# A change to a kernel

A Trainium2 kernel in Tile. Each change is traced through the code before it is run; then its result is given, and at the end why.

## The inputs

From the reference program:

~~~python
D_MODEL = 1024
BATCH = 1
SEQ = 512
DEPTH = 1
CHUNK = 64
CONV_CH = D_MODEL
CONV_WIDTH = 31
SG_WIDTH = D_MODEL
SG_HEADS = 8
SG_HEAD_DIM = SG_WIDTH // SG_HEADS
SG_BLOCK = 128
N_GROUPS = 4
EXPERTS_PER_GROUP = 8
N_EXPERTS = N_GROUPS * EXPERTS_PER_GROUP
TOP_K = 2
D_EXPERT = D_MODEL // 2
EXPERT_BLOCK = 256
IN_COLS = 2 * CONV_CH + 2 * SG_WIDTH + 2 * D_MODEL
EPS = 1e-6
DEPTH_2 = 2
N_META = 16
MIX_WIDTH = D_MODEL
ATTN_WIDTH = MIX_WIDTH // 2
CONV_WIDTH_2 = MIX_WIDTH - ATTN_WIDTH
HEAD_DIM = 64
N_Q_HEADS = ATTN_WIDTH // HEAD_DIM
N_KV_HEADS = 2
GROUP = N_Q_HEADS // N_KV_HEADS
KV_WIDTH = N_KV_HEADS * HEAD_DIM
CONV_GROUPS = 8
CONV_K = 3
WINDOW = 128
BLOCK = 128
LEAD_PAD = BLOCK - N_META
ROPE_THETA = 500000.0
ROT_DIM = HEAD_DIM // 4
D_FF = 4 * D_MODEL
IN_WIDTH = ATTN_WIDTH + 2 * KV_WIDTH + 3 * CONV_WIDTH_2
_drawn_inputs = setup_inputs
def setup_inputs(seed=0):
    out = dict(first_inputs(seed))
    for name, value in second_inputs(seed + 1).items():
        if name != "x":
            out[name + "_2"] = value
    return out
def setup_inputs(seed=0):
    import zlib
    import numpy as np
    out = dict(_drawn_inputs(seed))
    spreads = {}
    factors = {'sg_ln_g': 8.712,
     'b_sg': 18.482,
     'b_router_group': 50.854,
     'b_router_expert': 31.675,
     'sinks_2': 8.0,
     'conv_b': 3.312,
     'conv_ln_g': 5.864,
     'conv_ln_b': 6.898,
     'b_conv_out': 2.813,
     'sg_ln_b': 23.046,
     'b_sg_out': 3.339,
     'b_out': 3.79,
     'norm_ffn_g': 5.009}
    for name, (base, spread) in spreads.items():
        noise = np.random.default_rng([zlib.crc32(name.encode()), seed]).standard_normal(out[name].shape)
        drawn = base * np.exp(spread * noise) if base else spread * noise
        out[name] = __import__('jax').numpy.asarray(drawn.astype(out[name].dtype))
    for name, factor in factors.items():
        out[name] = (out[name] * factor).astype(out[name].dtype)
    return out
~~~

## The kernel

This version passes the check below. Parts that the changes do not touch are left out, as marked.

~~~python
from collections import deque
from contextlib import ExitStack
import numpy as np
import concourse.bacc as _bacc
import concourse.bass as bass
import concourse.tile as tile
from concourse import mybir
from concourse.bass import ds
from concourse.bass_utils import run_bass_kernel_spmd
F32 = mybir.dt.float32
F32R = mybir.dt.float32r
BF16 = mybir.dt.bfloat16
I32 = mybir.dt.int32
AF = mybir.ActivationFunctionType
ALU = mybir.AluOpType
AX = mybir.AxisListType
PSUM = bass.MemoryType.PSUM
D = 1024
KC = 8
T = 512
NT = 4
EPS = 1e-6
TAPS = 31
UNIT = 1024
NE = 32
NSTAT = 2
NHEAVY = 6
KEY = 1024
EARLY = 3
STEP = 0.64
LOWER = 3
class Cols:
    def __init__(self, spec):
        self.at, n = {}, 0
        for name, w in spec:
            self.at[name] = (n, w)
            n += w
        self.n = n
C1 = Cols([
    ("g_mix", 8), ("b_a1", 8), ("b_a2", 8), ("b_u", 8), ("b_ga", 8), ("b_gb", 8),
    ("conv_b", 8), ("cln_g", 8), ("cln_b", 8), ("b_co", 8), ("b_so", 8), ("b_out", 8),
    ("g_ffn", 8), ("g_fin", 8), ("g_sg", 8), ("conv_w", 8 * TAPS),
])
CS = Cols([
    ("ident", 128), ("tri", 128), ("ii", 64), ("eye32", 32), ("iota64", 64), ("iota128", 128), ("iota32", 32),
    ("g4", 4), ("e8", 8), ("sort", 32), ("cap", 32), ("off", 1), ("pid", 1), ("p64", 1),
])
C2 = Cols([("pre", 8), ("post", 8), ("mpre", 8), ("mpost", 8), ("ag", 4), ("cg", 4), ("cw", 12)])
class Stream:
    def __init__(self, nc, raw, parts, ahead):
        self.nc, self.raw, self.parts, self.ahead = nc, raw, parts, ahead
        self.todo, self.ready, self.split = deque(), deque(), 0
        self.late, self.lag = deque(), False
    def plan(self, *sources):
        self.todo.extend((s, True) for s in sources)
    def plan_raw(self, *sources):
        self.todo.extend((s, False) for s in sources)
    def _emit(self):
        nc = self.nc
        src, cut = self.todo.popleft()
        src = src() if callable(src) else src
        w = self.raw.tile([128, UNIT], F32, tag="raw", name="raw")
        nc.sync.dma_start(w, src)
        if not cut:
            self.ready.append((w, None))
            return
        hi = self.parts.tile([128, UNIT], F32R, tag="whi", name="whi")
        lo = self.parts.tile([128, UNIT], F32R, tag="wlo", name="wlo")
        nc.scalar.activation(hi, w, AF.Copy)
        self.late.append((lo, w, hi))
        if not self.lag:
            self.lower()
        self.ready.append((hi, lo))
        self.split += 1
    def lower(self):
        while self.late:
            lo, w, hi = self.late.popleft()
            self.nc.vector.tensor_tensor(lo, w, hi.bitcast(F32), op=ALU.subtract)
    def begin(self, n, parts):
        src, m = [self.todo.popleft()[0] for _ in range(n)], UNIT // parts
        w = [self.raw.tile([128, UNIT], F32, tag="raw", name="raw") for _ in range(n)]
        for _ in range(n):
            self.ready.append((self.parts.tile([128, UNIT], F32R, tag="whi", name="whi"),
                               self.parts.tile([128, UNIT], F32R, tag="wlo", name="wlo")))
            self.split += 1
        pieces = [(i, slice(j * m, j * m + m)) for j in range(parts) for i in range(n)]
        self.cuts = deque((w[i], self.ready[i], s) for i, s in pieces)
        return [lambda i=i, s=s: self.nc.sync.dma_start(w[i][:, s], src[i][:, s]) for i, s in pieces]
    def cut(self, n):
        for _ in range(n):
            w, (hi, lo), s = self.cuts.popleft()
            self.nc.scalar.activation(hi[:, s], w[:, s], AF.Copy)
            self.nc.vector.tensor_tensor(lo[:, s], w[:, s], hi[:, s].bitcast(F32), op=ALU.subtract)
    def get(self, ahead=None):
        self.prefetch(1 + (self.ahead if ahead is None else ahead))
        u = self.ready.popleft()
        if u[1] is not None:
            self.split -= 1
        return u
    def prefetch(self, n):
        while self.todo and (not self.ready or self.split < n and len(self.ready) - self.split < 6):
            self._emit()
class Kernel:
    def __init__(self, tc, a, dbg=None):
        self.tc, self.nc, self.a, self.dbg = tc, tc.nc, a, dbg or {}
        self.bg = deque()
    def run_bg(self, n):
        while n > 0 and self.bg:
            n -= self.bg.popleft()()
    def split(self, hi, lo, src):
        self.nc.scalar.activation(hi, src, AF.Copy)
        self.nc.vector.tensor_tensor(lo, src, hi.bitcast(F32), op=ALU.subtract)
    def mm3(self, out, whi, wlo, xhi, xlo, first, last):
        mm = self.nc.tensor.matmul
        mm(out, whi, xhi, start=first, stop=False)
        mm(out, whi, xlo, start=False, stop=False)
        mm(out, wlo, xhi, start=False, stop=last)
    def dense(self, ps, x, w=None):
        hi, lo = w or self.ws.get()
        for k in range(KC):
            s = slice(k * 128, (k + 1) * 128)
            self.mm3(ps, hi[:, s], lo[:, s], x[k][0], x[k][1], k == 0, k == KC - 1)
    def mm3x(self, out, shi, slo, whi, wlo, first, last):
        mm = self.nc.tensor.matmul
        mm(out, shi, whi, start=first, stop=False)
        mm(out, shi, wlo, start=False, stop=False)
        mm(out, slo, whi, start=False, stop=last)
    def rstd_cols(self, ps, r, tiles, acc, mean):
        nc = self.nc
        for i, (o, n) in enumerate(tiles):
            nc.tensor.matmul(ps[:n, i:i + 1], acc[:, o:o + n], mean, start=True, stop=True)
        for s in self.runs(tiles):
            n = tiles[s.start][1]
            nc.scalar.activation(r[:n, s], ps[:n, s], AF.Sqrt, bias=self.eps[:n])
            nc.vector.reciprocal(r[:n, s], r[:n, s])
    @staticmethod
    def runs(tiles):
        s = 0
        while s < len(tiles):
            e = s
            while e < len(tiles) and tiles[e][1] == tiles[s][1]:
                e += 1
            yield slice(s, e)
            s = e
    def diag(self, out, r, tiles):
        for i, (o, n) in enumerate(tiles):
            self.nc.vector.tensor_scalar(out[:n, o:o + n], self.ident[:n, :n], r[:n, i:i + 1], None, op0=ALU.mult)
    def bcast(self, ps, r, diag, tiles):
        self.diag(diag, r, tiles)
        self.nc.tensor.matmul(ps, self.ones, diag, start=True, stop=True)
    def consts(self, pool):
        nc, a = self.nc, self.a
        self.cs = pool.tile([128, CS.n], F32, name="cs")
        self.ident = self.cst("ident")
        self.ones = pool.tile([128, 128], F32, name="ones")
        nc.vector.memset(self.ones, 1.0)
        self.mean = pool.tile([128, 128], F32, name="mean")
        nc.vector.memset(self.mean, 1.0 / D)
        self.eps = pool.tile([128, 1], F32, name="eps")
        nc.vector.memset(self.eps, EPS)
        self.ones_b = pool.tile([128, 128], BF16, name="ones_b")
        nc.vector.memset(self.ones_b, 1.0)
        self.tri_b = pool.tile([128, 128], BF16, name="tri_b")
        self.cp = pool
        self.c1 = pool.tile([128, C1.n], F32, name="c1")
        self.c2t = pool.tile([128, 2, C2.n], F32, name="c2t")
    def load_consts(self, name, *cols):
        s = slice(*(cols or (None,)))
        self.nc.sync.dma_start(getattr(self, name)[:, s], self.a[name][:, s])
    def cst(self, name, n=None):
        o, w = CS.at[name]
        return self.cs[:, o:o + (n or w)]
    def col(self, name, i):
        o, _ = C1.at[name]
        return self.c1[:, o + i:o + i + 1]
    TT = [(i * 128, 128) for i in range(NT)]
    def chunk(self, name, dt=F32):
        return self.ck.tile([128, T], dt, tag="ck", bufs=39, name=name)
    def bank(self, name, shape=(128, T)):
        return self.ps.tile(list(shape), F32, tag="bank", bufs=8, name=name)
    def block1(self, x1):
        nc, tc, a, ws = self.nc, self.tc, self.a, self.ws
        chunk, bank, col = self.chunk, self.bank, self.col
        tt, ts, stt, act = nc.vector.tensor_tensor, nc.vector.tensor_scalar, nc.vector.scalar_tensor_tensor, nc.scalar.activation
        mm = nc.tensor.matmul
        bg, lanes, due, state = deque(), deque(), [], {"credit": 0.0}
        def spend(us):
            state["credit"] -= us
        def tick(us=STEP):
            state["credit"] = min(state["credit"] + us, 2.0)
            for e in list(due):
                e[0] -= 1
                if e[0] <= 0:
                    due.remove(e)
                    e[1]()
            while (bg or lanes) and state["credit"] > 0:
                work()
        def work():
            if bg:
                us, f = bg.popleft()
            else:
                us, f = lanes[0].popleft()
                if not lanes[0]:
                    lanes.popleft()
                elif len(lanes) > 1:
                    lanes[0], lanes[1] = lanes[1], lanes[0]
            spend(us)
            f()
        held = []
        def lag(hi=None, lo=None, src=None):
            if hi is not None:
                act(hi, src, AF.Copy)
            if held:
                o, i, h = held.pop()
                tt(o, i, h.bitcast(F32), op=ALU.subtract)
            if hi is not None:
                held.append((lo, src, hi))
        def later(steps, f):
            due.append([steps, f])
        def fetch(n):
            ws.lag = True
            ws.prefetch(n)
            ws.lag = False
            spend(1.13 * len(ws.late))
            later(LOWER, ws.lower)
        def products(ps, x, tail=0, ahead=4):
            w = [ws.get(0) for _ in ps]
            steps = [(i, k) for k in range(KC - tail) for i in range(len(ps))] if not tail else \
                [(i, k) for i in range(len(ps)) for k in range(KC - tail)]
            steps += [(i, k) for i in range(len(ps)) for k in range(KC - tail, KC)]
            for i, k in steps:
                s = slice(k * 128, (k + 1) * 128)
                self.mm3(ps[i], w[i][0][:, s], w[i][1][:, s], x[k][0], x[k][1], k == 0, k == KC - 1)
                if (i, k) == (0, KC // 2):
                    fetch(ahead + 1 - len(ps))
                tick()
        with ExitStack() as es:
            rp = es.enter_context(tc.tile_pool(name="rp1", bufs=1, side="right", reuse_waits="tile"))
            def tmp(name, dt=F32):
                return rp.tile([128, T], dt, tag="tmp", bufs=5, name=name)
            def small(name):
                return rp.tile([128, NT], F32, tag="small", bufs=4, name=name)
            act(rp.tile([128, 1], F32, name="soon"), self.eps, AF.Sqrt)
# ... lines 244 to 269 left out
            def rms():
                pr, r = bank("pr"), small("r")
                self.rstd_cols(pr, r, self.TT, acc, self.mean[:, :1])
                diag = tmp("diag")
                self.diag(diag, r, self.TT)
                later(4, lambda: rms_rows(diag))
            def rms_rows(diag):
                pb = bank("pb")
                mm(pb, self.ones, diag, start=True, stop=True)
                act(rsb, pb, AF.Copy)
                act(rp.tile([128, 1], F32, name="early"), self.eps, AF.Sigmoid)
                bg.extend((1.3, lambda c=c: normed(c)) for c in range(KC))
                bg.append(first.pop())
            def normed(c):
                n, hl = tmp("xn"), (chunk("xnh", F32R), chunk("xnl", F32R))
                stt(n, x1[c], col("g_mix", c), rsb, op0=ALU.mult, op1=ALU.mult)
                lag(*hl, n)
                xn.append(hl)
                if c == KC - 1:
                    lag()
            wst = rp.tile([128, 8, 128], F32, name="wst")
            rows = {}
            ones_r = rp.tile([2, 128], F32R, name="ones_r")
# ... lines 293 to 295 left out
            def padded(name):
                return rp.tile([128, T + ypad], F32, tag="A", bufs=KC, name=name)
            def tap(c, i):
                s = A[c][:, i:i + T]
                w = self.c1[:, C1.at["conv_w"][0] + c * TAPS + i:][:, :1]
                if i == 0:
                    act(y[c], s, AF.Identity, bias=col("conv_b", c), scale=w)
                else:
                    stt(y[c], s, w, y[c], op0=ALU.mult, op1=ALU.add)
            done, yn = [], []
            def sum_y(c):
                done.append(c)
                if "sums" in state:
                    later(2, cn_mean)
            def sums():
                state["sums"] = 0
                for _ in done:
                    later(2, cn_mean)
            def cn_mean():
                n = state["sums"]
                if n == 0:
                    state["mu"] = bank("mu")
                mm(state["mu"], self.mean, y[done[n]], start=n == 0, stop=n == KC - 1)
                state["sums"] += 1
                if n == KC - 1:
                    bg.extend((0.6, lambda c=c: cn_sub(c)) for c in range(KC))
            def cn_sub(c):
                tt(y[c], y[c], state["mu"], op=ALU.subtract)
                sq = tmp("sq")
                act(sq, y[c], AF.Square)
                sqs.append(sq)
                if c > 1:
                    sum_sq()
                if c == KC - 1:
                    sum_sq()
                    later(1, cn_rstd)
            sqs = deque()
            def sum_sq():
                spend(0.6)
                first = sqs.popleft() if "acc" not in state else state["acc"]
                if "acc" not in state:
                    state["acc"] = tmp("acc2")
                tt(state["acc"], first, sqs.popleft(), op=ALU.add)
            def cn_rstd():
                pr, r = bank("pr"), small("r")
                self.rstd_cols(pr, r, self.TT, state["acc"], self.mean[:, :1])
                diag = tmp("diag")
                self.diag(diag, r, self.TT)
                later(4, lambda: cn_rows(diag))
            def cn_rows(diag):
                state["r"] = bank("pb")
                mm(state["r"], self.ones, diag, start=True, stop=True)
                for f in [(1.3, lambda c=c: cn_out(c)) for c in range(KC)]:
                    bg.append(f)
            def cn_out(c):
                tt(y[c], y[c], state["r"], op=ALU.mult)
                act(y[c], y[c], AF.Silu, bias=col("cln_b", c), scale=col("cln_g", c))
                yn.append((chunk("yh", F32R), chunk("yl", F32R)))
                lag(*yn[c], y[c])
                if c == KC - 1:
                    lag()
            def taps(c):
                lanes.append(deque([(0.66 if i else 0.05, lambda i=i: tap(c, i)) for i in range(TAPS)]
                                   + [(0.0, lambda: sum_y(c))]))
            def gate_a(c, p2):
                sg = tmp("sg")
                act(sg, p2, AF.Sigmoid, bias=col("b_a2", c))
                return sg
            def gated(c, p1, sg):
                A[c] = padded("A")
                nc.gpsimd.memset(A[c][:, :ypad], 0.0)
                stt(A[c][:, ypad:], p1, col("b_a1", c), sg, op0=ALU.add, op1=ALU.mult)
            def scaled(p):
                t = tmp("t")
                tt(t, p, rsb, op=ALU.mult)
                return t
# ... lines 372 to 382 left out
                    def early(c=c, p2=p2, p1=p1):
                        sg = gate_a(c, scaled(p2))
                        bg.appendleft((1.3, lambda: late(c, p1, sg)))
                    def late(c, p1, sg):
                        gated(c, scaled(p1), sg)
                        taps(c)
# ... lines 389 to 404 left out
                        def row(i, n=1):
                            return bass.AP(tensor=a["rows"].tensor, offset=a["rows"].offset + i * D + h * T, ap=[[0, n], [1, T]])
# ... lines 407 to 418 left out
            st = rp.tile([128, NT, 2, 6], F32, name="st")
# ... lines 420 to 439 left out
            def v_stats(t):
                for h in range(2):
                    nc.vector.bn_stats(st[:, t, h], v[t][h])
            mv = rp.tile([128, NT, 2], F32, name="mv")
            sd, nm = small("sd"), small("nm")
            def v_scale():
                for t in range(NT):
                    nc.vector.bn_aggr(mv[:, t], st[:, t])
                act(sd, mv[:, :, 1], AF.Sqrt, bias=self.eps)
                nc.vector.reciprocal(sd, sd)
                stt(nm, mv[:, :, 0], -1.0, sd, op0=ALU.mult, op1=ALU.mult)
            def v_norm(t):
                for h in range(2):
                    act(v[t][h], v[t][h], AF.Identity, bias=nm[:, t:t + 1], scale=sd[:, t:t + 1])
            def sg_bias():
                for h in range(2):
                    pw = bank("pw")
                    mm(pw[0:1], self.ones[:, 0:1], wst[:, 4 * h:4 * h + 4].rearrange("p h q -> p (h q)"), start=True, stop=True)
                    act(rows[2, h][0:1], pw[0:1], AF.Copy)
            sgb = [chunk("sgb") for _ in range(2)]
            def sg_rows(i):
                pw = bank("pw")
                for h in range(4):
                    o = slice(h * 128, h * 128 + 128)
                    mm(pw[:, o], rows[1, i][:, o], rows[2, i][:, o], start=True, stop=True)
                act(sgb[i], pw, AF.Copy)
# ... lines 466 to 485 left out
            def head(h):
                p, sv = bank("psg"), tmp("sv")
                for t in range(NT):
                    mm(p[:, t * 128:(t + 1) * 128], v[t][h // 4][:, (h % 4) * 128:(h % 4) * 128 + 128],
                       wst[:, h, :], start=True, stop=True)
                spend(1.9 - 0.85)
                stt(sv.rearrange("p (t q) -> p t q", t=NT), p.rearrange("p (t q) -> p t q", t=NT), col("g_sg", h),
                    sgb[h // 4][:, None, (h % 4) * 128:(h % 4) * 128 + 128].to_broadcast([128, NT, 128]),
                    op0=ALU.mult, op1=ALU.add)
                tt(sv, sv, u[h], op=ALU.mult)
                s[h] = chunk("sh", F32R), chunk("sl", F32R)
                lag(*s[h], sv)
            mixb = []
            def gate_b(c):
                p = bank("p")
                products([p], xn)
                mixb.append(chunk("gb") if c < 6 else padded("gb")[:, :T])
                act(mixb[c], p, AF.Sigmoid, bias=col("b_gb", c))
            def sg_out(c):
                p = bank("p")
                products([p], s)
                spend(0.66)
                stt(mixb[c], p, col("b_so", c), mixb[c], op0=ALU.add, op1=ALU.mult)
# ... lines 509 to 529 left out
            def conv_out(c, p):
                stt(ga[c], p, col("b_co", c), ga[c], op0=ALU.add, op1=ALU.mult)
                tt(mixb[c], mixb[c], ga[c], op=ALU.add)
                mix.append((chunk("mh", F32R), chunk("ml", F32R)))
                self.split(*mix[c], mixb[c])
# ... lines 535 to 542 left out
    def mixed(self, x1, mix, rp, rt):
        nc = self.nc
        wr = rp.tile([128, KC, 4 + NE], F32, name="wr")
# ... lines 546 to 551 left out
        tok = rt.tile([128, NT, D], F32, name="tok")
        pl = [self.bank("pl") for _ in range(NT)]
        def tokens(c):
            for t in range(NT):
                nc.tensor.matmul(pl[t][:, :4 + NE], hg[c][:, t * 128:(t + 1) * 128], wr[:, c, :],
                                 start=c == 0, stop=c == KC - 1)
            p = self.bank("pt")
            for t in range(NT):
                nc.tensor.transpose(p[:, t * 128:(t + 1) * 128], hg[c][:, t * 128:(t + 1) * 128], self.ident)
            nc.scalar.activation(tok[:, :, c * 128:(c + 1) * 128], p.rearrange("p (t f) -> p t f", t=NT), AF.Copy)
        for c in range(KC):
# ... lines 563 to 574 left out
            if c == KC - 2:
                nc.scalar.activation(rp.tile([128, 1], F32, name="warm"), self.eps, AF.Sqrt)
        tokens(KC - 1)
        return acc, tok, pl
    def warm(self, n):
        p = self.bank("warm")
        for _ in range(n):
            self.nc.tensor.matmul(p.rearrange("p (a b) -> p a b", a=4), self.ones_b,
                                  self.ones_b[:, None, :].to_broadcast([128, 4, 128]), start=True, stop=True)
    def router(self, acc, tok, pl, rp):
        nc, a = self.nc, self.a
        V, tt = nc.vector, nc.vector.tensor_tensor
        def new(name, *shape, dt=F32, pool=None):
            return (pool or rp).tile([128] + list(shape), dt, name=name)
        def keep(name, *shape, dt=F32):
            return new(name, *shape, dt=dt, pool=self.cp)
        def first(name, vals, m, iota, n):
            e = new(name + "_e", NT, n)
            tt(e, vals, m[:, :, None].to_broadcast([128, NT, n]), op=ALU.is_equal)
            io = iota[:, None, :].to_broadcast([128, NT, n])
            tt(e, e, io, op=ALU.mult)
            i = new(name + "_i", NT)
            V.tensor_reduce(i, e, op=ALU.min, axis=AX.X)
            o = new(name + "_o", NT, n)
            tt(o, io, i[:, :, None].to_broadcast([128, NT, n]), op=ALU.is_equal)
            return o
# ... lines 601 to 605 left out
        L = new("L", NT, n)
# ... lines 607 to 614 left out
        def lower(h):
            for t in range(NT):
                hl[t][h] = self.chunk("hl", F32R)
                V.scalar_tensor_tensor(hl[t][h], tok[:, t, h * 512:h * 512 + 512], r[:, t:t + 1],
                                       hh[t][h].bitcast(F32), op0=ALU.mult, op1=ALU.subtract)
# ... lines 620 to 635 left out
        A = []
# ... lines 637 to 640 left out
        A = [t.rearrange("p t g e -> p t (g e)") for t in A]
# ... lines 642 to 680 left out
        def order():
            ck = new("ck", NE)
            V.scalar_tensor_tensor(ck, cnt, float(NE), self.cst("sort"), op0=ALU.mult, op1=ALU.add)
            for i in range(2):
                g = gt[i].rearrange("p (a b) -> p a b", b=NE)
                tt(g, ck[:, None, :].to_broadcast([128, 16, NE]),
                   ck[:, i * 16:i * 16 + 16, None].to_broadcast([128, 16, NE]), op=ALU.is_gt)
                V.tensor_reduce(pos[:, i * 16:i * 16 + 16], g, op=ALU.add, axis=AX.X)
            pc = new("pc", 1)
            V.scalar_tensor_tensor(junk, pos, 1.0, self.cst("eye32"), op0=ALU.mult, op1=ALU.mult, accum_out=pc)
            V.tensor_scalar(pc, pc, self.cst("off"), None, op0=ALU.add)
            V.tensor_scalar(perm, self.cst("iota64"), pc, None, op0=ALU.is_equal)
# ... lines 693 to 705 left out
        def placed():
            pp = self.bank("pp")
            for t in range(NT):
                nc.tensor.matmul(pp[:, t * 64:(t + 1) * 64], self.rwT[:64, t * 128:(t + 1) * 128], perm[:64],
                                 start=True, stop=True)
            self.rwp = keep("rwp", NT, 64)
            nc.scalar.activation(self.rwp, pp[:, :256].rearrange("p (t e) -> p t e", e=64), AF.Copy)
# ... lines 713 to 728 left out
        def keys_rows(i):
            pb, kb = self.bank("pb"), self.chunk("keyb")
            nc.tensor.matmul(pb, self.ones, kd[i], start=True, stop=True)
            nc.scalar.activation(kb, pb, AF.Copy)
            self.keyb.append(kb)
        def overs():
            pn = self.bank("pn")
            nc.tensor.matmul(pn[:, :NE], cc[:NE].to_broadcast([NE, 128]), perm[:NE, :NE], start=True, stop=True)
            over, self.nov, self.oov = new("over", NE), keep("nov", NE), keep("oov", NE)
            tt(over, pn[:, :NE], self.cst("cap"), op=ALU.subtract)
            V.tensor_scalar(self.nov, over, 0.0, None, op0=ALU.is_gt)
            for i in range(1, 4):
                V.scalar_tensor_tensor(self.nov, over, float(128 * i), self.nov, op0=ALU.is_gt, op1=ALU.add)
            self.ntot = keep("ntot", 1, dt=I32)
            with nc.allow_low_precision(reason="a small count"):
                V.tensor_reduce(self.ntot, self.nov, op=ALU.add, axis=AX.X)
        def starts(i):
            g = gt[i].rearrange("p (a b) -> p a b", b=NE)
            tt(g, self.cst("iota32")[:, None, :].to_broadcast([128, 16, NE]),
               self.cst("iota32")[:, i * 16:i * 16 + 16, None].to_broadcast([128, 16, NE]), op=ALU.is_lt)
            tt(g, g, self.nov[:, None, :].to_broadcast([128, 16, NE]), op=ALU.mult)
            V.tensor_reduce(self.oov[:, i * 16:i * 16 + 16], g, op=ALU.add, axis=AX.X)
        def begin():
            self.xg, self.onehot = {}, {}
            self.setup(0)
            self.warm(8)
            lower(0)
            lower(1)
            self.gather(0, 0, 1, 2, 3)
            order()
            weights()
            self.gather(0, 4, 5)
            self.gather(0, 6, 7)
        return begin, [order_pe, placed, keys, lambda: keys_rows(0), lambda: keys_rows(1), overs, lambda: starts(0), lambda: starts(1)]
    @staticmethod
    def places():
        heavies = [[p] for p in range(NSTAT, NSTAT + NHEAVY)]
        lights = [[p, p + 1] for p in range(NSTAT + NHEAVY, NE, 2)]
        groups, n = [[list(range(NSTAT))]], 0
        while heavies or lights:
            if heavies and (n % 3 < 2 or len(lights) < 2):
                groups.append([heavies.pop(0)] + ([lights.pop(0)] if lights else []))
            else:
                groups.append([lights.pop(0) for _ in range(min(2, len(lights)))])
            n += 1
        return groups
    @staticmethod
    def steps(groups):
        out, due = [], None
        for g, blocks in enumerate(groups):
            for b, ps in enumerate(blocks):
                for q in range(len(ps)):
                    out.append(("gu", g, b, q))
                    if due and q == 0:
                        out.append(due)
                due = ("down", g, b, 0)
        return out + [due]
# ... lines 786 to 788 left out
        def src(p, j):
            def get():
                if p < NSTAT:
                    return we[p, j]
                if p not in state:
                    state[p] = nc.sync.value_load(self.eoi[0:1, p:p + 1], min_val=0, max_val=NE - 1)
                return we[ds(state[p], 1), j].rearrange("o p n -> (o p) n")
            return get
# ... lines 797 to 802 left out
    def setup(self, g):
        blocks, table = self.groups[g], self.rwp if g else self.rw
        nb = len(blocks)
        P = []
# ... lines 807 to 834 left out
    def experts(self, x1, rp, rest):
# ... lines 836 to 839 left out
        def setup_weights(g):
            table = self.rwp if g else self.rw
            pw = self.bank("pw")
            for b, ps in enumerate(groups[g]):
                m = 128 // len(ps)
                for q, p in enumerate(ps):
                    for t in range(NT):
                        mm(pw[q * m:q * m + m, b:b + 1], onehot[g][t][:, b * 128 + q * m:b * 128 + q * m + m].bitcast(F32),
                           table[:, t, NE + p:NE + p + 1], start=t == 0, stop=t == NT - 1)
            wsl[g] = rp.tile([128, 2], F32, tag="wsl", bufs=4, name="wsl")
            V.tensor_copy(wsl[g][:, :len(groups[g])], pw[:, :len(groups[g])])
# ... lines 851 to 886 left out
        def to_tokens(g, b):
            ps = groups[g][b]
            base = rp.tile([128, 1], F32, tag="base", bufs=2, name="base")
            V.tensor_scalar(base, self.cst("pid" if len(ps) == 1 else "p64"), float(ps[0] * KEY), None, op0=ALU.add)
            pt = self.chunk("PT", F32R)
            V.tensor_scalar(pt, self.keyb[0], base, None, op0=ALU.is_equal)
            V.scalar_tensor_tensor(pt, self.keyb[1], base, pt.bitcast(F32), op0=ALU.is_equal, op1=ALU.add)
            return pt
        def down(g, b):
# ... lines 896 to 908 left out
            for h in range(2):
                yh = rp.tile([128, T], F32R, tag="y", bufs=12, name="yh")
                yl = rp.tile([128, T], F32R, tag="y", bufs=12, name="yl")
# ... lines 912 to 915 left out
        def combine(batch, c):
            pc = self.bank("pc")
            last = len(batch) - 1
            for n, (ys, pt) in enumerate(batch):
                yh, yl = ys[c // 4]
                s = slice((c % 4) * 128, (c % 4) * 128 + 128)
                mm(pc, yh[:, s], pt, start=n == 0, stop=False)
                mm(pc, yl[:, s], pt, start=False, stop=n == last)
            V.tensor_tensor(x1[c], x1[c], pc, op=ALU.add)
        class Spread:
            def __init__(self):
                self.pieces, self.left, self.credit = deque(), 1, 0.0
            def put(self, pieces, slots, wait):
                self.pieces.extend(pieces)
                self.left, self.credit, self.wait = slots, 0.0, wait
            def slot(self, n=1):
                if self.pieces:
                    self.left -= n
                    self.wait -= n
                    if self.wait < 0:
                        self.credit += n * len(self.pieces) / max(self.left + n, 1)
                        self.run(int(self.credit + 1e-6))
            def run(self, n):
                for _ in range(min(n, len(self.pieces))):
                    self.credit -= 1
                    self.pieces.popleft()()
        gathers, combines = Spread(), Spread()
        def slot(n=1):
            gathers.slot(n)
            combines.slot(n)
        def later(batch):
            if batch:
                combines.run(99)
                combines.put([lambda c=c: combine(batch, c) for c in range(KC)], 32, 4)
# ... lines 950 to 980 left out
            def fill(j):
                if j == 1 and prev:
                    hidden(*prev)
                if rest and (n_gu or j in (3, 5, 7)) and j > 1:
                    rest.popleft()()
                slot()
            prev = (g, b, q) + gu(g, b, q, fill)
            n_gu += 1
    def overflow(self, x1, rp):
# ... lines 990 to 992 left out
        ctr = rp.tile([128, 1], F32, name="ctr")
        V.memset(ctr, 0.0)
        n = nc.values_load(self.ntot[0:1, 0:1], min_val=0, max_val=NE + 16)
        with tc.For_i(0, n, 1):
            def new(name, *shape, dt=F32):
                return rp.tile([128] + list(shape), dt, name=name)
# ... lines 999 to 1039 left out
            def weights(j, h):
                w = self.chunk("ow")
                nc.sync.dma_start(w, self.a["we"][ds(e, 1), j].rearrange("o p n -> (o p) n")[:, h * 512:h * 512 + 512])
                return w
# ... lines 1044 to 1064 left out
            PT = self.chunk("oPT")
# ... lines 1066 to 1074 left out
    NM = 16
    N2 = 528
    MID = 272
    T2 = ([(0, 16), (16, 128), (144, 128)], [(272, 128), (400, 128)])
    def chunk2(self, name, dt=F32):
        return self.c2.tile([128, self.N2], dt, tag="c2", bufs=42, name=name)
    def pair(self, name):
        return self.p2.tile([128, 2, 512], F32, tag="mm", bufs=3, name=name)
    def b2(self, name):
        return self.p2.tile([128, 512], F32, tag="b", bufs=2, name=name)
    def half(self, meta, hf):
        return slice(self.MID, self.N2) if hf else slice(0 if meta else self.NM, self.MID)
    def tiles2(self, meta, hf):
        return self.T2[hf][(0 if meta or hf else 1):]
    def cols2(self, meta):
        return slice(0 if meta else self.NM, self.N2)
    def whole(self, ps, meta):
        if meta:
            n = self.N2 // 2
            return ps[:, :, :n], lambda t: t.rearrange("p (a n) -> p a n", a=2)
        return ps[:, 0], lambda t: t[:, self.NM:]
    def products(self, units, outs, x, hook=None, order=range(KC)):
        mm = self.nc.tensor.matmul
        for n, k in enumerate(order):
            if hook:
                hook(n)
            s = slice(k * 128, (k + 1) * 128)
            for (hi, lo), parts in zip(units, outs):
                for i, (w, xi) in enumerate(((hi, 0), (hi, 1), (lo, 0))):
                    for o, cols in parts:
                        mm(o, w[:, s], x[k][xi][:, cols], start=n == 0 and i == 0, stop=n == KC - 1 and i == 2)
    def parts(self, ps, meta):
        if not meta:
            return [(ps[:, 0], slice(self.NM, self.N2))]
        h = self.N2 // 2
        return [(ps[:, i, :h], slice(i * h, i * h + h)) for i in range(2)]
    def dense2(self, x, meta=True, hook=None):
        u, ps = self.ws.get(), self.pair("p")
        self.products([u], [self.parts(ps, meta)], x, hook)
        return self.whole(ps, meta)
    class Maker:
        def __init__(self, order, *stages):
            self.order, self.stages, self.n = list(order), stages, 0
        def step(self):
            for j, f in enumerate(self.stages):
                if 0 <= self.n - j < len(self.order):
                    f(self.order[self.n - j])
            self.n += 1
        def until(self, k):
            if k in self.order:
                while self.n < self.order.index(k) + len(self.stages):
                    self.step()
# ... lines 1127 to 1133 left out
                def hook(n, hf=hf, i=i):
                    if not hf:
                        return
                    at = i * KC + n - late
                    if at == 4:
                        chain.stats(0)
                    if at == 8:
                        chain.spread(0)
                    if at in (12, 15, 18, 21):
                        makers[0].step()
# ... lines 1144 to 1153 left out
            def hook(n):
                if hf == 0:
                    if n == 1:
                        chain.stats(1)
                    if n == 4:
                        chain.spread(1)
                    makers[n > 4].step()
                else:
                    makers[1].step()
                    if n == 7:
                        self.ws.prefetch(1)
                makers[hf].until(order[n])
# ... lines 1166 to 1169 left out
    class Chain:
        def __init__(self, k, mean, meta, cols=None):
            self.k, self.mean, self.meta, self.cols = k, mean, meta, cols
            self.acc = [k.c2.tile([128, k.MID], F32, tag="acc", bufs=4, name="acc") for _ in range(2)]
            self.started = [False] * 2
            self.pb, self.d = [None] * 2, [None] * 2
        def view(self, hf):
            c = self.k.half(self.meta, hf)
            o = hf * self.k.MID
            return self.acc[hf][:, c.start - o:c.stop - o]
        def add(self, hf, src):
            nc, k = self.k.nc, self.k
            v = self.view(hf)
            if not self.started[hf]:
                self.started[hf] = True
                nc.scalar.activation(v, src, AF.Square)
                return
            sq = k.c2.tile([128, k.MID], F32, tag="sq", bufs=2, name="sq")
            s = sq[:, :v.shape[-1]]
            nc.scalar.activation(s, src, AF.Square)
            nc.vector.tensor_tensor(v, v, s, op=ALU.add)
        def stats(self, hf):
# ... lines 1192 to 1194 left out
            pr, r = k.b2("pr"), k.c2.tile([128, 4], F32, tag="r", bufs=6, name="r")
# ... lines 1196 to 1209 left out
        def diag(self, hf, r, tiles):
            k, nc = self.k, self.k.nc
            self.d[hf] = d = k.c2.tile([128, k.MID], F32, tag="d", bufs=2, name="d")
            for i, (o, n) in enumerate(tiles):
                o -= hf * k.MID
                nc.vector.tensor_scalar(d[:n, o:o + n], k.ident[:n, :n], r[:n, i:i + 1], None, op0=ALU.mult)
        def spread(self, hf):
            k, nc = self.k, self.k.nc
            pb, d = k.b2("pb"), self.d[hf]
            s = 0 if hf else k.NM
            w = k.half(True, hf).stop - hf * k.MID
            nc.tensor.matmul(pb[:, s:w], k.ones, d[:, s:w], start=True, stop=True)
            if self.meta and not hf:
                nc.tensor.matmul(pb[:, :s], k.ones[:s], d[:s, :s], start=True, stop=True)
            c = k.half(self.meta, hf)
            self.pb[hf] = pb[:, c.start - hf * k.MID:c.stop - hf * k.MID]
        @staticmethod
        def squares(k, r, meta):
            out, o = [], 0 if meta else 1
            for n in (3 - o, 2):
                t = k.c2.tile([128, 4], F32, tag="pw", bufs=4, name="pw")
                k.nc.vector.tensor_tensor(t[:, :n], r[:, o:o + n], r[:, o:o + n], op=ALU.mult)
                out.append((r[:, o:o + n], t))
                o += n
            return out
        def powers(self):
            k, nc = self.k, self.k.nc
            out = []
            for hf in range(2):
# ... lines 1239 to 1241 left out
                t = [k.c2.tile([128, 4], F32, tag="pw", bufs=4, name="pw") for _ in range(2)]
# ... lines 1243 to 1250 left out
    def col2(self, l, name, i):
        o, _ = C2.at[name]
        return self.c2t[:, l, o + i:o + i + 1]
    def scaled_hi(self, hl, h, gain, cols):
        self.nc.scalar.activation(hl[0][:, cols], h[:, cols], AF.Copy, scale=gain)
    def scaled_lo(self, hl, h, gain, cols):
        self.nc.vector.scalar_tensor_tensor(hl[1][:, cols], h[:, cols], gain, hl[0][:, cols].bitcast(F32),
                                            op0=ALU.mult, op1=ALU.subtract)
    def hl2(self, name):
        return self.chunk2(name + "h", F32R), self.chunk2(name + "l", F32R)
    def block2(self, h, out):
        nc, a = self.nc, self.a
        V = nc.vector
# ... lines 1264 to 1266 left out
        ALL = slice(0, N2)
# ... lines 1268 to 1270 left out
        m512 = self.c2.tile([128, 1], F32, name="m512")
        V.memset(m512, 1.0 / 512)
        tab = self.c2.tile([128, 2, N2], F32, name="tab")
        nc.sync.dma_start(tab, a["rope"])
        rot = self.c2.tile([128, 128], F32, name="rot")
        nc.sync.dma_start(rot, a["rot"])
        nsnk = self.c2.tile([128, 2, 4, 2], F32, name="nsnk")
# ... lines 1278 to 1281 left out
        gg = self.c2.tile([128, KC], F32, name="gg")
# ... lines 1283 to 1299 left out
        def first(c):
            hl = self.hl2("a")
            act(hl[0][:, NM:], x2[c], AF.Copy, scale=gg[:, c:c + 1])
            stt(hl[1][:, NM:], x2[c], gg[:, c:c + 1], hl[0][:, NM:].bitcast(F32), op0=ALU.mult, op1=ALU.subtract)
            self.scaled_hi(hl, h[c], self.col2(0, "pre", c), slice(0, NM))
            self.scaled_lo(hl, h[c], self.col2(0, "pre", c), slice(0, NM))
            aa.append(hl)
            if c:
                squares(c - 1)
# ... lines 1309 to 1317 left out
        msk, ident_b = self.c2.tile([128, 256], BF16, name="msk"), self.c2.tile([128, 128], BF16, name="ident_b")
# ... lines 1319 to 1321 left out
        def factors():
            pr, r = self.b2("pr"), self.c2.tile([128, 3, 5], F32, name="rf")
# ... lines 1324 to 1343 left out
        def spread(chain, name):
            R = self.chunk2(name)
            for hf in range(2):
                chain.spread(hf)
                act(R[:, self.half(chain.meta, hf)], chain.pb[hf], AF.Copy)
            return R
        for l in range(2):
# ... lines 1351 to 1355 left out
            def residual(c):
                stt(x2[c], x2[c], self.col("g_fin", c), state["Rx"][:, NM:], op0=ALU.mult, op1=ALU.mult)
            def norm():
                if l == 0:
                    state["chains"], r = factors()
                else:
                    pre.stats(0)
                    pre.stats(1)
                    state["chains"] = [pre]
                    r = self.c2.tile([128, 5], F32, name="r5")
                    V.tensor_copy(r[:, :3], pre.r[0][:, :3])
                    V.tensor_copy(r[:, 3:], pre.r[1][:, :2])
                state["cols"] = Kernel.Chain.squares(self, r, meta)
            def norm_rows():
                state["R"] = spread(state["chains"][0], "R")
                tables()
            def norm_rest():
                if l == 0:
                    state["Rx"] = spread(state["chains"][1], "Rx")
                    later.extend([lambda c=c: residual(c) for c in range(KC)])
            def tables():
                R = state["R"]
                state["rr"], state["cr"], state["sr"] = (self.chunk2(n) for n in ("rr", "cr", "sr"))
                tt(state["rr"], R, R, op=ALU.mult)
                tt(state["cr"], tab[:, 0], R, op=ALU.mult)
                tt(state["sr"], tab[:, 1], R, op=ALU.mult)
            def rope(raw, meta):
                o = self.chunk2("q")
                cols = self.cols2(meta)
                pr = self.pair("prot")
                for p, c in self.parts(pr, meta):
                    nc.tensor.matmul(p, rot, raw[:, c], start=True, stop=True)
                p, view = self.whole(pr, meta)
                tt(view(o), p, view(state["sr"]), op=ALU.mult)
                tt(raw[:, cols], raw[:, cols], state["cr"][:, cols], op=ALU.mult)
                tt(o[:, cols], o[:, cols], raw[:, cols], op=ALU.add)
                return o
            vtok, vmeta = self.chunk2("vtok"), self.c2.tile([128, 128], F32, tag="vm", bufs=1, name="vm")
            q, raws = [None] * 4, {}
            def keys():
                state["k"] = rope(early[0], True)
            def query(i):
                q[i] = rope(raws.pop(i), meta)
            def value_rows():
                vT = early[1]
                tt(vT, vT, state["R"], op=ALU.mult)
            def value_tokens():
                vT = early[1]
                b, bm = self.b2("pvt"), self.b2("pvm")
                for t in range(NT):
                    nc.tensor.transpose(b[:, t * 128:t * 128 + 128], vT[:, NM + t * 128:NM + t * 128 + 128], self.ident)
                nc.tensor.transpose(bm[:NM, :128], vT[:, :NM], self.ident)
                act(vtok[:, :512], b, AF.Copy)
                act(vmeta[:NM], bm[:NM, :128], AF.Copy)
            yA = self.c2.tile([128, 4, N2], F32, tag="yA", bufs=1, name="yA")
            class Tile:
                pass
            def scores(u, j):
                if j == 0:
                    u.S, u.pT = [[None] * 2 for _ in range(2)], {}
                    u.sm = self.c2.tile([128, 4, 4, 2], F32, tag="sm", bufs=3, name="sm")
# ... lines 1417 to 1432 left out
                for kv in range(2):
                    S = u.S[kv][j] = self.chunk2("S")[:nq, :2 * ncol].rearrange("p (h k) -> p h k", h=2)
# ... lines 1435 to 1438 left out
            def shares(u):
                nq = u.nq
                f = lambda i: u.sm[:nq, i]
                tt(f(3), f(3), f(2), op=ALU.add)
                V.reciprocal(f(1), f(3))
                for c in range(4):
                    for kv in range(2):
                        ts(u.S[kv][c // 2][:, c % 2], u.S[kv][c // 2][:, c % 2], f(1)[:, c, kv:kv + 1], None, op0=ALU.mult)
            def flip(u, n, kv):
                nq, (k0, kn, _) = u.nq, u.blocks[n]
                p = self.b2("pT")
                for c in range(4):
                    nc.tensor.transpose(p[:kn, c * nq:(c + 1) * nq], u.S[kv][c // 2][:, c % 2, k0:k0 + kn],
                                        self.ident[:nq, :nq])
                t = u.pT[n, kv] = self.chunk2("pTs")
                act(t[:kn, :4 * nq], p[:kn, :4 * nq], AF.Copy)
            def values(u):
                nq = u.nq
                p = self.b2("po")
                for n, (k0, kn, v) in enumerate(u.blocks):
                    for kv in range(2):
                        rs = slice(kv * 64, kv * 64 + 64)
                        nc.tensor.matmul(p[rs, :4 * nq], v[:kn, rs], u.pT[n, kv][:kn, :4 * nq],
                                         start=n == 0, stop=n == len(u.blocks) - 1)
                act(yA[:, :, u.q0:u.q0 + nq], p[:, :4 * nq].rearrange("p (c q) -> p c q", c=4), AF.Copy)
            def tile(t):
                u = Tile()
                u.nq, u.q0 = 128, NM + t * 128
                u.k0 = 0 if t == 0 else u.q0 - 128
                u.ncol = 144 if t == 0 else 256
                u.m0 = 256 - u.ncol
                own = vtok[:, t * 128:t * 128 + 128]
                if t == 0:
                    u.blocks = [(0, NM, vmeta), (NM, 128, own)]
                else:
                    u.blocks = [(0, 128, vtok[:, t * 128 - 128:t * 128]), (128, 128, own)]
                return u
# ... lines 1476 to 1479 left out
            def attn_sum(hf):
                for i in range(4):
                    ca.add(hf, yA[:, i, self.half(meta, hf)])
            def attn_out(hf, i):
                if hf == 0:
                    ys[i] = self.hl2("y")
                c = self.half(meta, hf)
                f = yA[:, i, c]
                stt(f, f, col("ag", i), ca.pb[hf], op0=ALU.mult, op1=ALU.mult)
                act(ys[i][0][:, c], f, AF.Copy)
            def attn_outs(hf):
                c = self.half(meta, hf)
                for i in range(4):
                    attn_out(hf, i)
                for i in range(4):
                    tt(ys[i][1][:, c], yA[:, i, c], ys[i][0][:, c].bitcast(F32), op=ALU.subtract)
            work = {}
            def at(i, n, f, *v):
                work.setdefault((i, n), []).append(lambda: f(*v))
# ... lines 1499 to 1555 left out
            def gated(i, hf, p, c):
                tt(yB[i + 1][:, c], p, yB[i + 1][:, c], op=ALU.mult)
                cb.add(hf, yB[i + 1][:, c])
                if (hf, i) == (0, 1):
                    ca.stats(1)
                if (hf, i) == (1, 0):
                    ca.spread(1)
                    attn_outs(1)
            def conv_out(hf):
                c = self.half(meta, hf)
                def weighted(n):
                    f = yB[n - 4][:, c]
                    if hf == 0:
                        ys[n] = self.hl2("y")
                    stt(f, f, col("cg", n - 4), cb.pb[hf], op0=ALU.mult, op1=ALU.mult)
                    act(ys[n][0][:, c], f, AF.Copy)
                def lower(n):
                    tt(ys[n][1][:, c], yB[n - 4][:, c], ys[n][0][:, c].bitcast(F32), op=ALU.subtract)
                return range(4, KC), weighted, lower
            makers = self.leave(aa, meta, gated, cb, conv_out, 3)
            post, oo = Chain(mean, meta), [None] * KC
            def projected(i, hf, p, c):
                if hf == 0:
                    oo[i] = self.chunk2("o")
                post.add(hf, p)
                act(oo[i][:, c], p, AF.Copy)
# ... lines 1582 to 1592 left out
                    def normed(c):
                        stt(o[c][:, cols], o[c][:, cols], col(gain, c), chain.pb[hf], op0=ALU.mult, op1=ALU.mult)
                    def plus(c):
                        tt(h[c][:, cols], h[c][:, cols], o[c][:, cols], op=ALU.add)
                        if dst is not None:
                            if hf == 0:
                                dst[c] = self.hl2("a")
                            self.scaled_hi(dst[c], h[c], pre(c), cols)
                    def lower(c):
                        self.scaled_lo(dst[c], h[c], pre(c), cols)
# ... lines 1603 to 1608 left out
            def rectified(i, hf, p, c):
                if hf == 0:
                    early.append(self.chunk2("t"))
                act(early[i][:, c], p, AF.Relu)
# ... lines 1613 to 1647 left out
            def summed(i, hf, p, c):
                f = ff[i + 5][:, c]
                tt(f, f, p, op=ALU.add)
                fin.add(hf, f)
            if last:
                def put(make):
                    def out_(hf):
                        order, normed, plus = make(hf)
                        cols = self.half(False, hf)
                        def stored(c):
                            plus(c)
                            nc.sync.dma_start(out[c][:, cols.start - NM:cols.stop - NM], h[c][:, cols])
                        return order, normed, stored
                    return out_
# ... lines 1662 to 1669 left out
                def copied(i, hf, p, c):
                    if hf == 0:
                        early.append(self.chunk2("e"))
                    act(early[i][:, c], p, AF.Copy)
# ... lines 1674 to 1678 left out
def units_dense(w):
    k, m = w.shape
    return w.reshape(k // 128, 128, m // 128, 128).transpose(2, 1, 0, 3).reshape(m // 128, 128, k)
def units_rows(w, n):
    k, m = w.shape
    g = UNIT // n
    return w.reshape(k // 128 // g, g, 128, m // n, n).transpose(3, 0, 2, 1, 4).reshape(-1, 128, UNIT)
def interleave(a, b):
    k, m = a.shape
    return np.stack([a.reshape(k, m // 128, 128), b.reshape(k, m // 128, 128)], axis=2).reshape(k, 2 * m)
HEADS = [0, 4, 1, 5, 2, 6, 3, 7]
# ... lines 1690 to 1778 left out
def body(tc, a):
    nc = tc.nc
    with ExitStack() as es:
        k = Kernel(tc, a)
        cp = es.enter_context(tc.tile_pool(name="cp", bufs=1))
        raw = es.enter_context(tc.tile_pool(name="raw", bufs=8))
        parts = es.enter_context(tc.tile_pool(name="parts", bufs=5))
# ... lines 1786 to 1791 left out
        h = [cp.tile([128, Kernel.N2], F32, tag=f"h{c}", name=f"h{c}") for c in range(KC)]
# ... lines 1793 to 1796 left out
        with ExitStack() as e1:
            k.ck = e1.enter_context(tc.tile_pool(name="ck", bufs=1))
            k.ps = e1.enter_context(tc.tile_pool(name="ps", bufs=1, space=PSUM))
            mix = k.block1(x2)
            with tc.tile_pool(name="rs", bufs=1, side="right", reuse_waits="tile") as rs:
                with tc.tile_pool(name="rt", bufs=1, side="right", reuse_waits="tile") as rt:
# ... lines 1803 to 1805 left out
                with tc.tile_pool(name="rp", bufs=1, side="right", reuse_waits="tile") as rp:
                    k.experts(x2, rp, rest)
                with tc.tile_pool(name="ro", bufs=1, side="right", reuse_waits="tile") as ro:
                    k.overflow(x2, ro)
        k.c2 = es.enter_context(tc.tile_pool(name="c2", bufs=1, reuse_waits="tile"))
        k.p2 = es.enter_context(tc.tile_pool(name="p2", bufs=1, space=PSUM, reuse_waits="tile"))
        k.block2(h, a["out"])
def kernel(**inputs):
    arrays = pack(inputs)
    nc = _bacc.Bacc("TRN2", target_bir_lowering=False, num_devices=1)
    a = {n: nc.dram_tensor(f"in_{n}", v.shape, F32, kind="ExternalInput").ap() for n, v in arrays.items()}
    a["out"] = nc.dram_tensor("out_0", [KC, 128, T], F32, kind="ExternalOutput").ap()
    with tile.TileContext(nc) as tc:
        body(tc, a)
    r = run_bass_kernel_spmd(nc, [{f"in_{n}": v for n, v in arrays.items()}], core_ids=[0])
    return np.ascontiguousarray(r.results[0]["out_0"].reshape(D, T).T)[None]
~~~

## The check

Each version is built for the chip and then run in the instruction-level simulator with its race detector on. The run must end, and the outputs must be finite and agree with the reference within bounds. A version can fail by a data race, a semaphore race, a deadlock, NaN or inf, wrong values, a read of memory that it has not written, or a refusal by the build. The simulator fills memory that was never written with NaN and refuses most reads of bytes that still belong to an earlier tile. Tile gives a tile its slot at its first write; tiles of one tag take their slots in the order in which the code first writes them, while other ready work may be reordered; a deadlock over slots is found when the kernel is built.

## Change 1, to the kernel above

~~~diff
--- before.py
+++ after.py
@@ -28,7 +28,7 @@
 KEY = 1024
 EARLY = 3
 STEP = 0.64
-LOWER = 3
+LOWER = 4
 class Cols:
     def __init__(self, spec):
         self.at, n = {}, 0
~~~

### Trace

1. The diff has one hunk: `LOWER = 3` becomes `LOWER = 4`. The only printed use is `later(LOWER, ws.lower)` in `fetch` of `block1`. It moves the emission point of `tensor_tensor(lo, w, hi.bitcast(F32), op=ALU.subtract)`, which writes a "wlo" tile and reads "raw" and "whi" tiles. No shape, pool size, bank or index changes.

2. Question: does the delayed subtraction still get emitted before the matmuls that read `lo`? `later` appends `[4, ws.lower]` to `due`, and `tick` does `e[0] -= 1` and runs the entry at `e[0] <= 0`. In `products` with one bank, steps are k = 0..7. At (0, 4) the line `fetch(ahead + 1 - len(ps))` runs before that step's `tick()`. The counter goes 4 to 3 at k=4, 2 at k=5, 1 at k=6, and 0 at k=7. So `lower` is emitted in the last tick of the same call. With 3 it came at k=6. The margin is now exactly zero ticks, yet the call still contains the emission.

3. Two banks without a tail: the order is (0,0),(1,0) and so on, with the fetch at (0,4), the ninth of sixteen steps. Eight ticks remain, its own included; `lower` falls at (1,5). With a tail of 4, the first eight steps cover k = 0..3 of both banks, then (0,4)..(0,7),(1,4)..(1,7): eight ticks again. With a smaller tail the fetch is earlier still. Every printed form of the call drains the counter inside itself.

4. Which units could be taken unlowered? `w = [ws.get(0) for _ in ps]` stands at the head of `products`, and by step 2 the previous call's `late` is empty by then. In addition `get` pops the oldest unit of `ready`, while `late` holds the newest. In a middle trip, one unit is popped, `split` is 3, and `fetch(4)` adds one cut unit behind three older ones. If `ready` is empty, `prefetch(1)` emits with `self.lag` False, and `_emit` then calls `self.lower()` at once, flushing everything in order. A unit reaching a matmul with an unwritten `lo` is excluded on these lines.

5. Slots of "wlo" and "whi": `bufs=5`. One unit in use plus `fetch(4)` gives 1 + 4 = 5 live. With two banks, 2 + 3 = 5. The subtraction at k=7 needs at most the fifth slot, or one released by matmuls already in the stream from an earlier call. `late` is a deque popped from the left, so "wlo" first writes keep the order of their units. Does a "wlo" write wait on a matmul of its own later use? No: that matmul is emitted after it.

6. Raw slots: "raw" has 8 buffers, and the subtraction is the last reader of `w`. Another raw write comes from `_emit`, reached by the next `get` or `fetch`, after `lower` at k=7. No printed raw write falls between the fetch and the moved subtraction, so no DMA is made to wait for a reader that the code has not yet emitted.

7. Neighbours on VectorE: the `while` loop in `tick` at k=6 now emits its work (taps, `normed`, `cn_sub`, `cn_out`) ahead of the subtraction. Do these need anything that the subtraction produces? They never read a weight unit. Their "tmp", "ck" and "bank" slots are not held by `raw`, `whi` or `wlo`, so no cycle is formed. `spend(1.13 * len(ws.late))` runs at the fetch as before, so the credit and number of work items are unchanged. Other `due` entries keep their own counts; one inserted alongside may merely run before `lower` in a tick.

8. Last trip: the final `products` call also emits `lower` at k=7, so nothing remains in `due` from it when block1 proceeds. Several parts of `block1` are left out and might fetch with other tick counts; they are not guessed at. Operand dtypes and memories of the moved instruction are the same, and Tile derives its waits from the new place.

9. Weighing: no value changes, only one VectorE subtraction moves later by one tick. The riskiest access is the read of `lo` by the next product; it is closed by the four ticks k=4..7 in a one-bank call and by the FIFO pop of the oldest unit. The forecast is a pass, with the residual risk in the unprinted lines of `block1`.

Verdict before the run: it passes the check (chance of passing: 94 in 100).

### Result

The version passed the check.

## Why change 1 passed

A near version read memory that it had not written, or went out of bounds:

~~~text
RuntimeError: Attempt to read data for sbuf tensor wlo_307 (id: 64) accessed memory that's uninitialized
~~~

From that version to this one:

~~~diff
--- before.py
+++ after.py
@@ -29,5 +29,5 @@
 EARLY = 3
 STEP = 0.64
-LOWER = 5
+LOWER = 4
 class Cols:
     def __init__(self, spec):
~~~

The riskiest place is the deferred subtraction that first writes `lo`. `fetch` registers it with `later(LOWER, ws.lower)`, and only `tick` counts it down. In a one-bank `products` call the fetch comes at k=4, before that step's tick, so four ticks remain: k=4, 5, 6 and 7. A count of 4 expires on the last of them, and the whole `late` queue is lowered before the call returns. A two-bank call has at least eight ticks left.

The near version's 5 leaves the count at 1 after k=7. The write then waits for a tick after the next call's first `mm3`, which already reads `lo`, or for a later cut unit whose `_emit` calls `self.lower()`. If the next `ws.get` pops a unit still in `late`, or no later tick comes in time, a matmul is traced before the write. The message, an uninitialized read of `wlo_307`, fits that. Which call did it is not printed; a call with a small `ahead`, or the end of `block1`, is likely. The rule comes from the code: a deferral is safe here if it expires within the ticks its caller still issues, since Tile orders a read only after writes traced before it.

On a chip. No chip run of this version is shown, and a pass in the simulator leaves that open.

The trace in hindsight. The forecast was right. Step 2 decided it: the counter goes 4, 3, 2, 1, 0 over k=4 to k=7, so the write stays inside the call with no tick to spare. The near version's failure at 5 confirms that this margin is real. It also shows that the popping of the oldest unit, used in steps 4 and 9, does not protect by itself. Step 3 covered calls in left-out lines of `block1` only by the general form of `products`, and step 8 left other fetches there open; the pass settles that none of them breaks in the simulator.

To carry over. When a change lengthens a countdown that defers a tile's first write, count the ticks left after it is armed in the shortest call and require expiry before that call returns or its unit can be read.
